# A change to a kernel

A Trainium2 kernel in Tile. Each change is traced through the code before it is run; then its result is given, and at the end why.

## The inputs

From the reference program:

~~~python
D_MODEL = 1024
BATCH = 1
SEQ = 1024
DEPTH = 1
DIFF_HEADS = 4
DIFF_HEAD_DIM = 64
DIFF_VAL_DIM = 2 * DIFF_HEAD_DIM
RET_HEADS = 4
RET_KEY_DIM = 64
RET_VAL_DIM = 128
D_FF = 256 * ((8 * D_MODEL // 3 + 255) // 256)
CONV_WIDTH = 3
Q_BLOCK = 128
RET_CHUNK = 128
NORM_EPS = 1e-6
SUBLN_EPS = 1e-5
SPLIT_SIZES = (
    DIFF_HEADS * DIFF_HEAD_DIM,
    DIFF_HEADS * DIFF_HEAD_DIM,
    DIFF_HEADS * DIFF_HEAD_DIM,
    DIFF_HEADS * DIFF_HEAD_DIM,
    DIFF_HEADS * DIFF_VAL_DIM,
    RET_HEADS * RET_KEY_DIM,
    RET_HEADS * RET_KEY_DIM,
    RET_HEADS * RET_VAL_DIM,
    RET_HEADS * RET_VAL_DIM,
    D_MODEL,
    D_MODEL,
)
D_IN = sum(SPLIT_SIZES)
kernel_name = 'hybrid_diffattn_retention_convffn'
_drawn_inputs = setup_inputs
def setup_inputs(seed: int = 0) -> dict:
    key = jax.random.key(seed)
    ks = jax.random.split(key, 20)
    L, D, F = DEPTH, D_MODEL, D_FF
    nrm = lambda k, shape, fan: jax.random.normal(k, shape, jnp.float32) * (fan ** -0.5)
    gain = lambda k, shape: 1.0 + 0.02 * jax.random.normal(k, shape, jnp.float32)
    return {
        'x': jax.random.normal(ks[0], (BATCH, SEQ, D), jnp.float32),
        'g_mix': gain(ks[1], (L, D)),
        'w_in': nrm(ks[2], (L, D, D_IN), D),
        'lam_q1': 0.1 * jax.random.normal(ks[3], (L, DIFF_HEAD_DIM), jnp.float32),
        'lam_k1': 0.1 * jax.random.normal(ks[4], (L, DIFF_HEAD_DIM), jnp.float32),
        'lam_q2': 0.1 * jax.random.normal(ks[5], (L, DIFF_HEAD_DIM), jnp.float32),
        'lam_k2': 0.1 * jax.random.normal(ks[6], (L, DIFF_HEAD_DIM), jnp.float32),
        'g_diff_sub': gain(ks[7], (L, DIFF_VAL_DIM)),
        'w_diff_proj': nrm(ks[8], (L, DIFF_HEADS * DIFF_VAL_DIM, D), DIFF_HEADS * DIFF_VAL_DIM),
        'w_ret_proj': nrm(ks[9], (L, RET_HEADS * RET_VAL_DIM, D), RET_HEADS * RET_VAL_DIM),
        'w_out': nrm(ks[10], (L, D, D), D),
        'g_ffn': gain(ks[11], (L, D)),
        'w_up': nrm(ks[12], (L, D, 2 * F), D),
        'conv_w': nrm(ks[13], (L, CONV_WIDTH, 2 * F), CONV_WIDTH),
        'conv_b': 0.01 * jax.random.normal(ks[14], (L, 2 * F), jnp.float32),
        'w_down': nrm(ks[15], (L, F, D), F),
        'g_final': gain(ks[16], (D,)),
    }
def setup_inputs(seed=0):
    import zlib
    import numpy as np
    out = dict(_drawn_inputs(seed))
    spreads = {}
    factors = {'lam_q1': 4.679,
     'lam_k1': 3.392,
     'lam_q2': 8.0,
     'g_diff_sub': 6.256,
     'g_ffn': 4.07,
     'conv_b': 8.0,
     'g_final': 2.861}
    for name, (base, spread) in spreads.items():
        noise = np.random.default_rng([zlib.crc32(name.encode()), seed]).standard_normal(out[name].shape)
        drawn = base * np.exp(spread * noise) if base else spread * noise
        out[name] = __import__('jax').numpy.asarray(drawn.astype(out[name].dtype))
    for name, factor in factors.items():
        out[name] = (out[name] * factor).astype(out[name].dtype)
    return out
~~~

## The kernel

This version passes the check below. Parts that the changes do not touch are left out, as marked.

~~~python
import math
from contextlib import ExitStack
import numpy as np
import concourse.bass as bass
import concourse.tile as tile
from concourse import mybir
from concourse._compat import with_exitstack
F32 = mybir.dt.float32
F32R = mybir.dt.float32r
AF = mybir.ActivationFunctionType
ALU = mybir.AluOpType
PSUM = bass.MemoryType.PSUM
P = 128
S = 1024
D = 1024
NST = S // P
KB = D // P
NH = 4
HD = 64
DV = 128
DFF = 2816
NF = DFF // P
EPS = 1e-6
SUB_EPS = 1e-5
LAM_INIT = 0.8 - 0.6 * math.exp(0.0)
MASKED = 1e30
ND = NH * HD
GAMMAS = (1.0 - 2.0 ** (-5.0 - np.arange(NH, dtype=np.float32))).astype(np.float32)
LOG_G = np.log(GAMMAS).astype(np.float32)
SLOPES = [2.0 ** (-8.0 * (h + 1.0) / NH) for h in range(NH)]
BUFS = {
    "h0": 8, "h1": 8, "vo": 6, "br": 9, "c": 4, "s": 6, "g": 1, "wraw": 2, "whi": 2, "wlo": 2, "at": 3, "kd": 2, "st": 2,
}
PAR_SUB = 2 * NF * 4
PAR_GAIN = PAR_SUB + 1
PAR_N = PAR_GAIN + 3 * KB
C_ID = 0
C_DT = C_ID + P
C_QD = C_DT + NH * P
C_KD = C_QD + 2 * P
C_ONE = C_KD + NH
C_N = C_ONE + P
O_Q1, O_Q2, O_K1, O_K2 = 0, ND, 2 * ND, 3 * ND
O_VA = 4 * ND
O_QR = O_VA + NH * DV
O_KR = O_QR + ND
O_VR = O_KR + ND
O_GR = O_VR + NH * DV
O_GA = O_GR + NH * DV
O_GT = O_GA + D
def _unit_columns(w, cols):
    k = w.shape[0] // P
    return w[:, cols].reshape(k, P, len(cols)).transpose(1, 0, 2).reshape(P, k * len(cols))
def _weights(w_in, w_diff, w_ret, w_out, w_up, w_down):
    units = {}
    out = []
    def add(name, block):
        units[name] = (sum(b.size for b in out), block.shape[1])
        out.append(block)
    def halves(name, w, lo):
        for kh in range(2):
            add((*name, kh), _unit_columns(w[kh * 512 : (kh + 1) * 512], np.arange(lo, lo + 256)))
# ... lines 63 to 74 left out
    blocks = [np.arange(j * P, (j + 1) * P) for j in range(KB)]
# ... lines 76 to 83 left out
    def quadrants(name, w, lo, hi):
        for q, (row, c) in enumerate(((lo, 0), (hi, 0), (lo, 512), (hi, 512))):
            add((*name, q), w[row * P : (row + 1) * P, c : c + 512])
# ... lines 87 to 110 left out
def hybrid_block(ctx: ExitStack, tc: tile.TileContext, units, xT, wall, lams, pars, consts, dist, out):
    nc = tc.nc
    one = ctx.enter_context(tc.tile_pool(name="one", bufs=1))
    tp = ctx.enter_context(tc.tile_pool(name="tp", bufs=2))
    dram = ctx.enter_context(tc.tile_pool(name="dram", bufs=1, space=bass.MemoryType.DRAM))
    small = ctx.enter_context(tc.tile_pool(name="small", bufs=4))
    def t4(tag, name, dt=F32, shape=(P, 1024)):
        return tp.tile(list(shape), dt, tag=tag, name=name, bufs=BUFS[tag])
    cst = one.tile([P, C_N], F32, name="cst")
    par = one.tile([P, PAR_N], F32, name="par")
# ... lines 121 to 123 left out
    eps = one.tile([P, 2], F32, name="eps")
    nc.vector.memset(eps[:, 0:1], EPS)
    nc.vector.memset(eps[:, 1:2], SUB_EPS)
    eps_n, eps_s = eps[:, 0:1], eps[:, 1:2]
    def gain(i, k):
        at = PAR_GAIN + i * KB + k
        return par[:, at : at + 1]
    def split(src, hi, lo, engine=nc.vector):
        nc.scalar.activation(hi, src, AF.Copy)
        engine.tensor_tensor(lo, src, hi.bitcast(F32), op=ALU.subtract)
    class Queue:
        last = None
        def load(self, out, in_):
            with tc.issue_after(self.last):
                inst = nc.sync.dma_start(out=out, in_=in_)
            self.last = inst.ins
        def load_unit(self, out, name):
            at, width = units[name]
            self.load(out, wall[at : at + P * width].rearrange("(p c) -> p c", p=P))
    queue = Queue()
    table = one.tile([P, 1], F32, name="table")
    def weight(name, tag=None, engine=nc.vector, parts=1):
        n = "_".join(map(str, name))
        at, width = units[name]
        raw = t4("wraw", f"raw_{n}")
# ... lines 149 to 160 left out
    def product(ps, terms):
        n = 3 * len(terms)
        i = 0
        for (wh, wl), (ah, al) in terms:
            for w, a in ((wh, ah), (wh, al), (wl, ah)):
                nc.tensor.matmul(ps, w, a, start=i == 0, stop=i == n - 1)
                i += 1
    def channel_major(ps, w, act, n, c):
        cs = slice(c * 512, (c + 1) * 512)
        product(ps, [(tuple(t[:, k * P : (k + 1) * P] for t in w), tuple(t[:, cs] for t in act(k))) for k in range(n)])
    hT = [[t4(f"h{e}", f"hT{e}_{k}", F32R) for k in range(KB)] for e in range(2)]
    def of_h(k):
        return [t[k] for t in hT]
    class Squares:
        def __init__(self, ssum, cs, name, engine=nc.gpsimd, last=1):
            self.ssum, self.n, self.cs, self.name, self.engine, self.last = ssum[:, cs], 0, cs, name, engine, last
        def add(self, src):
            self.n += 1
            if self.n == 1:
                nc.scalar.activation(self.ssum, src, AF.Square)
                return
            sq = t4("at", f"sq_{self.name}_{self.n}", shape=(P, self.cs.stop - self.cs.start))
            nc.scalar.activation(sq, src, AF.Square)
            engine = nc.vector if self.n > KB - self.last else self.engine
            engine.tensor_tensor(self.ssum, self.ssum, sq, op=ALU.add)
        def rstd(self, tiny):
            n = (self.cs.stop - self.cs.start) // P
            r = small.tile([P, 4], F32, tag="rst", name=f"rst_{self.name}", bufs=2)[:, :n]
            for i in range(n):
                nc.tensor.matmul(
                    tiny[:, i : i + 1], self.ssum[:, i * P : (i + 1) * P], ones[:, 0:1], start=True, stop=True
                )
            nc.scalar.activation(r, tiny[:, :n], AF.Sqrt, bias=eps_n, scale=1.0 / D)
            nc.vector.reciprocal(r, r)
            return r
    def across(r, ps, name):
        n = r.shape[1]
        diag = t4("at", f"diag_{name}", shape=(P, 512))
        for i in range(n):
            nc.vector.tensor_scalar(diag[:, i * P : (i + 1) * P], ident, r[:, i : i + 1], None, op0=ALU.mult)
        nc.tensor.matmul(ps, ones, diag[:, : n * P], start=True, stop=True)
        return ps
    with ExitStack() as first:
        pp = first.enter_context(tc.tile_pool(name="pp", bufs=2, space=PSUM))
        turn = [0]
        def psum(tags, name):
            turn[0] += 1
            return pp.tile([P, 512], F32, tag=tags[turn[0] % len(tags)], name=name)
        va = [t4("vo", f"va{h}", shape=(P, NST, DV)) for h in range(NH)]
        ssum = t4("g", "ssum")
        first_ps = [psum("gxbr", f"ps_va0_{i}")[:, 0:256] for i in range(NST)]
        squares = [Squares(ssum, slice(c * 512, (c + 1) * 512), f"x{c}") for c in range(2)]
# ... lines 213 to 237 left out
        def to_va(st, p, ps):
            for h in range(2 * p, 2 * p + 2):
                nc.scalar.activation(va[h][:, st, :], ps[:, h % 2 * DV : (h % 2 + 1) * DV], AF.Copy)
# ... lines 241 to 243 left out
        rows = [across(rst_x[c], psum("r", f"row_x{c}"), f"x{c}") for c in range(2)]
# ... lines 245 to 258 left out
        def normalize(src, h, k, cs, g, row, dst, helper):
            nc.vector.scalar_tensor_tensor(h, src, gain(g, k), row, op0=ALU.mult, op1=ALU.mult)
            nc.scalar.activation(dst[0][k][:, cs], h, AF.Copy)
            helper.tensor_tensor(dst[1][k][:, cs], h, dst[0][k][:, cs].bitcast(F32), op=ALU.subtract)
# ... lines 263 to 277 left out
        nlam = one.tile([P, 1], F32, name="nlam")
        lsum = one.tile([P, 2], F32, name="lsum")
# ... lines 280 to 285 left out
        def row_major(name, dst, tags):
            w = [weight((*name, kh)) for kh in range(2)]
            for st in range(NST):
# ... lines 289 to 299 left out
                nc.scalar.activation(dst(st), ps, AF.Copy)
        def gemm(name, tags, nm, done, engine=nc.vector):
            w = weight(name, engine=engine)
            for c in range(2):
                ps = psum(tags, f"ps{nm}_{c}")
                channel_major(ps, w, of_h, KB, c)
                done(slice(c * 512, (c + 1) * 512), ps)
        oa = []
        ssq_a = one.tile([P, NST * NH], F32, name="ssq_a")
# ... lines 309 to 314 left out
            def queries(cs, ps):
                for q, a, b in ((qs[0], low, top), (qs[1], top, low)):
                    nc.scalar.activation(q[a, cs], ps[a], AF.Copy, scale=sc)
                    nc.vector.scalar_tensor_tensor(
                        q[b, cs], ps[a], sc, q[a, cs].bitcast(F32), op0=ALU.mult, op1=ALU.subtract
                    )
            def keys(cs, ps):
                for (kh, kl), a in zip(ks, (low, top)):
                    for b in (low, top):
                        nc.scalar.activation(kh[b, cs], ps[a], AF.Copy)
                    for b in (low, top):
                        nc.vector.tensor_tensor(kl[b, cs], ps[a], kh[a, cs].bitcast(F32), op=ALU.subtract)
# ... lines 327 to 329 left out
        def attention(h, qs, ks):
            oa.append(t4("vo", f"oa{h}", shape=(P, NST, DV)))
            for i in (3, 7, 6, 5, 4, 2, 1, 0):
                width = (i + 1) * P
                row = small.tile([P, 9], F32, tag="row", name=f"row{h}_{i}")
# ... lines 335 to 379 left out
        def retention_queries_keys(p):
            def queries(cs, ps):
                nc.vector.tensor_tensor(
                    rq[p][:, cs].rearrange("p (c s) -> p c s", c=4), ps.rearrange("p (c s) -> p c s", c=4),
                    qd_c[:, p].broadcast_to([P, 4, P]), op=ALU.mult,
                )
            def keys(cs, ps):
                nc.scalar.activation(rk[p][:, cs], ps, AF.Copy)
            gemm(("qr", p), "g", f"qr{p}", queries, nc.gpsimd)
            gemm(("kr", p), "g", f"kr{p}", keys, nc.gpsimd)
        sgr = []
        def retention_gate(h):
            t = t4("br" if h < 2 else "s", f"sgr{h}")
            def silu(cs, ps):
                nc.scalar.activation(t[:, cs], ps, AF.Sigmoid)
                nc.vector.tensor_tensor(t[:, cs], t[:, cs], ps, op=ALU.mult)
            gemm(("gr", h), "g", f"gr{h}", silu)
            sgr.append(t)
# ... lines 398 to 407 left out
        gd = one.tile([P, 1], F32, name="gd")
        nc.vector.tensor_scalar(gd, par[:, PAR_SUB : PAR_SUB + 1], 1.0 - LAM_INIT, None, op0=ALU.mult)
        def branch(o, ssq, of, nm, tags, finish):
            r = one.tile([P, NST * NH], F32, name=f"rstd_{nm}")
            nc.scalar.activation(r, ssq, AF.Sqrt, bias=eps_s, scale=1.0 / DV)
            nc.vector.reciprocal(r, r)
            for i in range(4):
                ri = r[:, i * 8 : (i + 1) * 8].rearrange("p (a b) -> p a b", b=1)
                nc.vector.tensor_tensor(o[i], o[i], ri.broadcast_to([P, 8, DV]), op=ALU.mult)
            res = []
            for h in range(NH):
                hi, lo = (t4(tags[h], f"{nm}{e}{h}", F32R) for e in range(2))
                for c in range(2):
                    pt = psum("b", f"pt{nm}{h}_{c}")
                    for k in range(4):
                        st = 4 * c + k
                        nc.tensor.transpose(pt[:, k * P : (k + 1) * P], of(h, st), ident)
                    cs = slice(c * 512, (c + 1) * 512)
                    finish(h, pt, hi[:, cs], lo[:, cs], cs)
                res.append((hi, lo))
            return res
        def finish_a(h, pt, hi, lo, cs):
            nc.scalar.activation(hi, pt, AF.Copy, scale=gd)
            nc.vector.scalar_tensor_tensor(lo, pt, gd, hi.bitcast(F32), op0=ALU.mult, op1=ALU.subtract)
        vr = [t4("vo", f"vr{i}", shape=(P, 2, 512)) for i in range(4)]
        aT = branch(oa, ssq_a, lambda h, st: oa[h][:, st, :], "a", ("c", "c", "br", "s"), finish_a)
        for p in range(2):
            row_major(("vr", p), lambda st: vr[st // 2][:, st % 2, p * 256 : (p + 1) * 256], "gx")
        orr = []
        ssq_r = one.tile([P, NST * NH], F32, name="ssq_r")
        state = None
        qz = t4("g", "qz", shape=(P, 2, 2, 2, P))
        nc.gpsimd.memset(qz, 0.0)
        for c in range(NST):
            cs = slice(c * P, (c + 1) * P)
            q = qz[:, c % 2]
            for p in range(2):
                for e, rows in ((0, low), (1, top)):
                    nc.gpsimd.tensor_copy(q[rows, p, e, :], rq[p][rows, cs])
            v = vr[c // 2][:, c % 2, :]
            heads = [(h, h // 2, slice((h % 2) * HD, (h % 2 + 1) * HD), slice(h * DV, (h + 1) * DV)) for h in range(NH)]
            pst = psum("r", f"pst{c}")
            for p in range(2):
                nc.tensor.matmul(
                    pst[:, p * 256 : (p + 1) * 256], rk[p][:, cs], q[:, p].rearrange("p e s -> p (e s)"), start=True, stop=True
                )
            sc = t4("at", f"rs{c}", shape=(P, 512))
            nc.vector.tensor_tensor(sc, pst, cst[:, C_DT : C_DT + NH * P], op=ALU.mult)
            po = psum("r", f"por{c}")
            for h, p, rows, hs in heads:
                nc.tensor.matmul(po[:, hs], sc[:, hs], v[:, hs], start=True, stop=c == 0)
                if c:
                    nc.tensor.matmul(po[:, hs], q[:, p, h % 2, :], state[:, p, :], start=False, stop=True)
            if c % 2 == 0:
                orr.append(t4("vo", f"or{c}", shape=(P, 2 * NH, DV)))
            od = orr[c // 2][:, c % 2 * NH : (c % 2 + 1) * NH, :]
            nc.vector.tensor_copy(od.rearrange("p h d -> p (h d)"), po)
            for h in range(NH):
                jk = t4("kd", f"jkr{c}_{h}", shape=(P, DV))
                nc.scalar.activation(jk, od[:, h, :], AF.Square, accum_out=ssq_r[:, c * NH + h : c * NH + h + 1])
            if c + 1 == NST:
                break
            pk = psum("r", f"pk{c}")[:, 0:256]
            for p in range(2):
                nc.tensor.transpose(pk[:, p * P : (p + 1) * P], rk[p][:, cs], ident)
            kd = t4("kd", f"kd{c}", shape=(P, 256))
            nc.vector.tensor_tensor(
                kd.rearrange("p (h d) -> p h d", h=NH), pk.rearrange("p (h d) -> p h d", h=NH),
                kd_c.broadcast_to([P, NH, HD]), op=ALU.mult,
            )
            pu = psum("r", f"pu{c}")
            for p in range(2):
                vs = slice(p * 256, (p + 1) * 256)
                nc.tensor.matmul(pu[:, vs], kd[:, p * P : (p + 1) * P], v[:, vs], start=True, stop=True)
            new = t4("st", f"state{c}", shape=(P, 2, DV))
            for h, p, rows, hs in heads:
                if c:
                    nc.vector.scalar_tensor_tensor(
                        new[rows, p, :], state[rows, p, :], math.exp(float(LOG_G[h]) * P), pu[rows, hs], op0=ALU.mult, op1=ALU.add
                    )
                else:
                    nc.vector.tensor_copy(new[rows, p, :], pu[rows, hs])
            state = new
        for h in range(2, NH):
            retention_gate(h)
        def gated(j, names, b, g):
            gemm((names[0], j), "gx", f"{names[0]}{j}", lambda cs, ps: nc.scalar.activation(g[:, cs], ps, AF.Sigmoid))
            w = weight((names[1], j))
            for c in range(2):
                cs = slice(c * 512, (c + 1) * 512)
                ps = psum("gx", f"ps{names[1]}{j}_{c}")
                channel_major(ps, w, lambda k: b[k], NH, c)
                nc.vector.tensor_tensor(g[:, cs], g[:, cs], ps, op=ALU.mult)
        merged = [t4("br" if j < 5 else "s" if j < 7 else "vo", f"merged{j}") for j in range(KB)]
        for j in range(KB):
            gated(j, ("ga", "pa"), aT, merged[j])
        def finish_r(h, pt, hi, lo, cs):
            y = t4("at", f"y{h}_{cs.start}", shape=(P, 512))
            nc.vector.tensor_tensor(y, pt, sgr[h][:, cs], op=ALU.mult)
            split(y, hi, lo)
        rT = branch(orr, ssq_r, lambda h, st: orr[st // 2][:, st % 2 * NH + h, :], "r", ("c", "c", "br", "br"), finish_r)
        for j in range(KB):
            g = t4("s", f"gr{j}")
            gated(j, ("gt", "pr"), rT, g)
            nc.gpsimd.tensor_tensor(merged[j], merged[j], g, op=ALU.add)
    pq = ctx.enter_context(tc.tile_pool(name="pq", bufs=4, space=PSUM, reuse_waits="tile"))
    PARTS = (1, 2, 6, 5, 7, 3, 4)
    first_half, second_half = slice(0, 512), slice(512, S)
    def bank(tag, name):
        return pq.tile([P, 512], F32, tag=tag, name=name)
    def form(tag, src, name, engine=nc.vector):
        t = t4(tag, name, F32R)
        split(src, t[:, 0:512], t[:, 512:], engine)
        return t
    def part(ps, ws, acts, start, stop, cols=slice(0, 512)):
        n = 3 * len(ws)
        i = 0
        for (w, at), a in zip(ws, acts):
            for x, y in ((0, 0), (0, 512), (512, 0)):
                nc.tensor.matmul(
                    ps[:, cols], w[:, x + at : x + at + P], a[:, y + cols.start : y + cols.stop],
                    start=start and i == 0, stop=stop and i == n - 1, skip_group_check=True,
                )
                i += 1
    def sub(out, a, b, engine=nc.gpsimd):
        engine.tensor_tensor(out, a, b, op=ALU.subtract)
    def plus(out, a, b, engine=nc.gpsimd):
        engine.tensor_tensor(out, a, b, op=ALU.add)
    n_forms = [0]
    def weight_form(src, name, engine=nc.vector):
        n_forms[0] += 1
        return form(("whi", "wlo")[n_forms[0] % 2], src, name, engine)
    class Resident:
        def __init__(self, name, first, second):
            self.name, self.tags = name, (first, second)
            self.u, self.v = {}, {}
        def load(self, k, q):
            tiles = (self.u, self.v)[q % 2]
            if q < 2:
                tiles[k] = t4(self.tags[q][k], f"{self.name}{'uv'[q]}{k}")
            queue.load_unit(tiles[k][:, q // 2 * 512 : q // 2 * 512 + 512], (self.name, k, q))
        def __call__(self, p, k):
            if p == 1:
                self.load(k, 0)
                return self.u[k][:, 0:512]
            if p == 2:
                self.load(k, 1)
                self.load(k, 2)
                sub(self.u[k][:, 0:512], self.u[k][:, 0:512], self.u[k][:, 512:])
                return self.v[k][:, 0:512]
            u, v = self.u[k], self.v[k]
            if p == 6:
                self.load(k, 3)
                s2 = t4("at", f"{self.name}s2_{k}", shape=(P, 512))
                sub(s2, v[:, 512:], u[:, 0:512], nc.vector)
                plus(u[:, 512:], u[:, 512:], v[:, 512:])
                sub(v[:, 0:512], v[:, 0:512], s2)
                return s2
            return {5: u[:, 512:], 7: u[:, 0:512], 3: v[:, 0:512], 4: v[:, 512:]}[p]
    def seven_parts(name, n, weights, acts, tag, evict, tails=(), before=(), loads=()):
        a = b = None
        for p in PARTS:
            if p in before:
                before[p]()
            if p == 1:
                a = [bank("a", f"{name}_a{d}") for d in range(4)]
            if p in (2, 5):
                b = [bank("b", f"{name}_b{p}_{d}") for d in range(4)]
            ps = a if p in (1, 6, 7, 4) else b
            n_last, columns = tails[p] if p in tails else (0, [slice(0, 512)])
            ws, las = [], []
            for k in range(n):
                w = weight_form(weights(p, k), f"w{name}{p}_{k}")
                act = form(tag, acts(p, k), f"a{name}{p}_{k}")
                if k < n - n_last:
                    for d in range(4):
                        part(ps[d], [(w, d * P)], [act], p in (1, 2, 5) and k == 0, k == n - 1)
                else:
                    ws.append(w)
                    las.append(act)
            if p in loads:
                loads[p]()
            for cols in columns:
                for d in range(4):
                    if ws:
                        part(ps[d], [(w, d * P) for w in ws], las, False, True, cols)
                    evict(p, d, ps[d], cols)
    HK = KB // 2
    x2, x2_saved = [], []
    t12 = [t4("br", f"t12_{k}") for k in range(HK)]
    def merged_side(p, k):
        b11, b12 = (merged[k][:, c] for c in (first_half, second_half))
        b21, b22 = (merged[k + HK][:, c] for c in (first_half, second_half))
        t1, t2 = t12[k][:, 0:512], t12[k][:, 512:]
        if p == 2:
            sub(t1, b12, b11, nc.vector)
            sub(t2, b22, t1, nc.vector)
            sub(b12, b22, b12)
        if p == 6:
            sub(b21, b21, t2)
        return {1: b11, 2: b21, 6: t2, 5: t1, 7: b12, 3: b22, 4: b21}[p]
    TARGET = {
        1: (0, first_half, 0), 2: (0, first_half, 1), 6: (0, second_half, 0), 5: (4, second_half, 0),
        7: (4, second_half, 1), 3: (0, second_half, 1), 4: (4, first_half, 1),
    }
    def into(x, squares, complete=None):
        def evict(p, d, ps, cols):
            block, cs, done = TARGET[p]
            y = x[block + d]
            cs = slice(cs.start + cols.start, cs.start + cols.stop)
            plus(y[:, cs], y[:, cs], ps[:, cols], nc.vector)
            if done:
                for sq in squares:
                    if sq.cs.start < cs.stop and cs.start < sq.cs.stop:
                        sq.add(y[:, sq.cs])
                if complete:
                    complete(block + d, cs)
        return evict
    def load_x2(tag, blocks):
        def go():
            for d in blocks:
                x2.append(t4(tag, f"x2_{d}"))
                x2_saved.append(dram.tile([P, S], F32, name=f"x2_saved{d}"))
                queue.load(x2[d], xT[d * P : (d + 1) * P, :])
        return go
    n1, n2 = second_half, first_half
    SIDES = {1: "h1", 2: "br", 5: "br", 6: "h0", 7: "h0", 3: "c", 4: "h1"}
    sides = {}
    def side(p, k, src):
        sides[p, k] = form("br" if (p, k) == (3, HK - 1) else SIDES[p], src, f"f{p}_{k}")
    def normalize_x2(k, cs, row):
        nc.vector.scalar_tensor_tensor(x2[k][:, cs], x2[k][:, cs], gain(1, k), row, op0=ALU.mult, op1=ALU.mult)
    def norm_row(sq):
        r = sq.rstd(bank("b", f"tiny_{sq.name}"))
        return across(r, bank("b", f"row_{sq.name}")[:, : sq.cs.stop - sq.cs.start], sq.name)
    ssum = t4("g", "ssum2")
    squares = [Squares(ssum, cs, f"f{i}", nc.vector, 4) for i, cs in enumerate((first_half, second_half))]
    EARLY = 4
    early_raw = []
    def raw_up(name, f, tag, note=""):
        t = t4(tag, f"raw_{name}{f}{note}")
        queue.load_unit(t, (name, f))
        return t
    def before_part_3():
        for f in range(EARLY):
            early_raw.append(raw_up("zg", f, "c", "e"))
    rows = {}
    def before_part_4():
        rows[1] = norm_row(squares[1])
        for k in range(HK):
            normalize_x2(k, n1, rows[1])
            side(1, k, x2[k][:, n1])
    tc.keep_in_program_order(nc.scalar.activation(table, eps_n, AF.Sqrt))
    seven_parts(
        "wo", HK, Resident("wo", ["wraw", "wraw", "h0", "h0"], ["h0"] * HK), merged_side, "vo",
        into(x2, squares, lambda d, cs: nc.sync.dma_start(out=x2_saved[d][:, cs], in_=x2[d][:, cs])),
        tails={p: (2, [slice(0, 512)]) for p in (3, 4)},
        before={3: before_part_3, 4: before_part_4}, loads={1: load_x2("s", range(4)), 5: load_x2("h1", range(4, KB))},
    )
    cw = par[:, 0 : 8 * NF].rearrange("p (s f c) -> p s f c", s=2, c=4)
    def up_part(ps, p, w, start, stop):
        part(ps, [(w, k * P) for k in range(HK)], [sides[p, k] for k in range(HK)], start, stop)
    def up_first(f, raw, engine=nc.vector):
        a = bank("a", f"up_a{f}")
        z = t4("vo", f"zg_{f}")
        up_part(a, 1, weight_form(raw[:, 0:512], f"wf1_{f}", engine), True, True)
        nc.scalar.activation(z[:, n1], a, AF.Copy)
        return a, z
    def up_second(f, raw, z, engine=nc.vector):
        b = bank("b", f"up_b{f}")
        up_part(b, 2, weight_form(raw[:, 512:], f"wf2_{f}", engine), True, True)
        plus(z[:, n1], z[:, n1], b, nc.vector)
    def up_fifth(f, s1):
        b = bank("b", f"up_c{f}")
        up_part(b, 5, weight_form(s1, f"wf5_{f}"), True, True)
        return b
    def up_rest(f, raw_g, raw_u, a, zg, b=None, before=lambda p: None):
        a11, a12, a21, a22 = raw_g[:, 0:512], raw_g[:, 512:], raw_u[:, 0:512], raw_u[:, 512:]
        sub(a11, a11, a21)
        s2 = t4("at", f"s2_{f}", shape=(P, 512))
        sub(s2, a22, a11)
        plus(a21, a21, a22)
        sub(a12, a12, s2)
        s1, s3, s4 = a21, a11, a12
        before(6)
        up_part(a, 6, weight_form(s2, f"wf6_{f}"), False, True)
        nc.scalar.activation(zg[:, n2], a, AF.Copy)
        if b is None:
            b = up_fifth(f, s1)
        zu = t4("vo", f"zu_{f}")
        nc.scalar.activation(zu[:, n2], b, AF.Copy)
        before(7)
        up_part(a, 7, weight_form(s3, f"wf7_{f}"), False, True)
        plus(zu[:, n2], zu[:, n2], a, nc.vector)
        before(3)
        up_part(b, 3, weight_form(s4, f"wf3_{f}"), False, True)
        plus(zg[:, n2], zg[:, n2], b, nc.vector)
        before(4)
        up_part(a, 4, weight_form(a22, f"wf4_{f}"), False, True)
        nc.scalar.activation(zu[:, n1], a, AF.Copy)
        return zg, zu
    def conv(z, side, f):
        y = t4("s", f"y{side}_{f}")
        t = cw[:, side, f, :]
        nc.scalar.activation(y, z, AF.Identity, bias=t[:, 3:4], scale=t[:, 2:3])
        nc.vector.scalar_tensor_tensor(y[:, 2:], z[:, : S - 2], t[:, 0:1], y[:, 2:], op0=ALU.mult, op1=ALU.add)
        nc.vector.scalar_tensor_tensor(y[:, 1:], z[:, : S - 1], t[:, 1:2], y[:, 1:], op0=ALU.mult, op1=ALU.add)
        return y
    FK = NF // 2
    saved = {}
    def save(p, k, src):
        saved[p, k] = dram.tile([P, 512], F32, name=f"act{p}_{k}")
        nc.sync.dma_start(out=saved[p, k], in_=src)
    even = [None]
    def gate(f, z):
        yg, yu = (conv(z[i], i, f) for i in range(2))
        nc.scalar.activation(yg, yg, AF.Silu)
        nc.vector.tensor_tensor(yg, yg, yu, op=ALU.mult)
        k = f // 2
        if f % 2 == 0:
            even[0] = yg
            save(1, k, yg[:, first_half])
            return
        b11, b12 = even[0][:, first_half], even[0][:, second_half]
        b21, b22 = yg[:, first_half], yg[:, second_half]
        save(2, k, b21)
        save(3, k, b22)
        ta, tb = t4("s", f"ta{k}"), t4("s", f"tb{k}")
        t1, t2, t3, t4n = ta[:, 0:512], ta[:, 512:], tb[:, 0:512], tb[:, 512:]
        sub(t1, b12, b11)
        sub(t2, b22, t1)
        sub(t3, b22, b12)
        sub(t4n, b21, t2)
        for p, t in ((5, t1), (6, t2), (7, t3), (4, t4n)):
            save(p, k, t)
    rows[0] = norm_row(squares[0])
    started = [up_first(f, early_raw[f], nc.gpsimd) for f in range(EARLY)]
    for k in range(HK):
        normalize_x2(HK + k, n1, rows[1])
        side(2, k, x2[HK + k][:, n1])
    for f in range(EARLY):
        up_second(f, early_raw[f], started[f][1], nc.gpsimd)
    row_sb = t4("at", "row_sb", shape=(P, 512))
    nc.scalar.activation(row_sb, rows[0], AF.Copy)
    fifth = []
    for k in range(HK):
        b11, b12, b22 = x2[k][:, n1], x2[k][:, n2], x2[HK + k][:, n2]
        normalize_x2(k, n2, rows[0])
        t1 = t4("at", f"t1_{k}", shape=(P, 512))
        sub(t1, b12, b11, nc.vector)
        side(5, k, t1)
        nc.scalar.activation(b22, b22, AF.Copy, scale=gain(1, HK + k))
        nc.gpsimd.tensor_tensor(b22, b22, row_sb, op=ALU.mult)
        sub(b11, b22, t1, nc.vector)
        sub(b12, b22, b12)
    for f in range(EARLY):
        raw = raw_up("zu", f, "wraw", "e")
        plus(raw[:, 0:512], raw[:, 0:512], raw[:, 512:])
        fifth.append(up_fifth(f, raw[:, 0:512]))
    def other_sides(p):
        for k in range(HK):
            if p == 6:
                side(6, k, x2[k][:, n1])
            if p == 7:
                side(7, k, x2[k][:, n2])
            if p == 3:
                side(3, k, x2[HK + k][:, n2])
            if p == 4:
                t = t4("at", f"t4_{k}", shape=(P, 512))
                sub(t, x2[HK + k][:, n1], x2[k][:, n1])
                side(4, k, t)
    def raws(f):
        return [raw_up(n, f, t) for n, t in zip(("zg", "zu"), ("g", "c") if f % 2 == 0 else ("wraw", "wraw"))]
    loaded = {0: raws(0)}
    waiting = None
    for f in range(NF):
        if f + 1 < NF:
            loaded[f + 1] = raws(f + 1)
        raw_g, raw_u = loaded.pop(f)
        if f < EARLY:
            z = up_rest(f, raw_g, raw_u, *started[f], fifth[f], other_sides if f == 0 else lambda p: None)
        else:
            a, zg = up_first(f, raw_g)
            up_second(f, raw_g, zg)
        if waiting:
            gate(*waiting)
        if f >= EARLY:
            z = up_rest(f, raw_g, raw_u, a, zg)
        waiting = f, z
    gate(*waiting)
    tc.keep_in_program_order(nc.scalar.activation(table, eps_n, AF.Sqrt))
    x3 = []
    def load_x3(blocks):
        def go():
            for d in blocks:
                x3.append(t4("vo" if d < 6 else "s", f"x3_{d}"))
                queue.load(x3[d], x2_saved[d])
        return go
    n_acts = [0]
    def gated_side(p, k):
        tag = ("wraw", "g", "wraw")[n_acts[0] % 3]
        n_acts[0] += 1
        t = t4(tag, f"act{p}_{k}_in")[:, 0:512]
        queue.load(t, saved[p, k])
        return t
    ssum = t4("s", "ssum3")
    columns = [slice(0, 256), slice(256, 512)]
    squares = [Squares(ssum, cs, f"y{i}", nc.gpsimd, 4) for i, cs in enumerate((*columns, second_half))]
    def finish(i):
        cs = squares[i].cs
        n = cs.stop - cs.start
        row = norm_row(squares[i])
        row_sb = t4("at", f"row_y{i}", shape=(P, n))
        nc.scalar.activation(row_sb, row, AF.Copy)
        for d in (4, 0, 5, 1, 6, 2, 7, 3):
            y = x3[d][:, cs]
            if d < 3:
                nc.scalar.activation(y, y, AF.Copy, scale=gain(2, d))
                nc.gpsimd.tensor_tensor(y, y, row_sb, op=ALU.mult)
            else:
                nc.vector.scalar_tensor_tensor(y, y, gain(2, d), row, op0=ALU.mult, op1=ALU.mult)
            nc.sync.dma_start(out=out[d * P : (d + 1) * P, cs], in_=y)
    up = [["h1"] * 4 + ["br"] * 4 + ["h0"] * 3, ["h0"] + ["br"] * 4 + ["h0"] * 4 + ["br", "h1"]]
    seven_parts(
        "wd", FK, Resident("wd", *up), gated_side, "c", into(x3, squares), tails={4: (3, columns)},
        before={4: lambda: finish(2)}, loads={1: load_x3(range(4)), 5: load_x3(range(4, KB))},
    )
    finish(0)
    finish(1)
def arrange(inputs):
    a = {k: np.asarray(v) for k, v in inputs.items()}
    units, blocks = _weights(a["w_in"][0], a["w_diff_proj"][0], a["w_ret_proj"][0], a["w_out"][0], a["w_up"][0], a["w_down"][0])
    wall = np.concatenate([b.ravel() for b in blocks])
    lams = np.concatenate([a[n].reshape(HD) for n in ("lam_q1", "lam_k1", "lam_q2", "lam_k2")])
    lams = np.ascontiguousarray(np.broadcast_to(lams[None], (P, 4 * HD)))
    taps = np.concatenate([a["conv_w"][0], a["conv_b"]], axis=0)
    taps = taps.reshape(4, 2, NF, P).transpose(3, 1, 2, 0).reshape(P, 8 * NF)
    gains = np.stack([g.reshape(KB, P) for g in (a["g_mix"], a["g_ffn"], a["g_final"])])
    gains = gains.transpose(2, 0, 1).reshape(P, 3 * KB)
    pars = np.ascontiguousarray(np.concatenate([taps, a["g_diff_sub"].reshape(P, 1), gains], axis=1))
    consts, dist = _constants()
# ... lines 849 to 853 left out
def build(units, arrays):
    import concourse.bacc as bacc
    nc = bacc.Bacc("TRN2", target_bir_lowering=False, num_devices=1)
    args = [nc.dram_tensor(f"in_{n}", a.shape, mybir.dt.from_np(a.dtype), kind="ExternalInput").ap() for n, a in arrays.items()]
    out = nc.dram_tensor("out_0", (D, S), F32, kind="ExternalOutput").ap()
    with tile.TileContext(nc, schedule_with_timeline_sim=True) as tc:
        hybrid_block(tc, units, *args, out)
    return nc
def kernel(**inputs):
    from concourse.bass_utils import run_bass_kernel_spmd
    units, arrays = arrange(inputs)
    nc = build(units, arrays)
    r = run_bass_kernel_spmd(nc, [{f"in_{n}": a for n, a in arrays.items()}], core_ids=[0])
    return np.ascontiguousarray(r.results[0]["out_0"].T).reshape(1, S, D)
~~~

## The check

Each version is built for the chip and then run in the instruction-level simulator with its race detector on. The run must end, and the outputs must be finite and agree with the reference within bounds. A version can fail by a data race, a semaphore race, a deadlock, NaN or inf, wrong values, a read of memory that it has not written, or a refusal by the build. The simulator fills memory that was never written with NaN and refuses most reads of bytes that still belong to an earlier tile. Tile gives a tile its slot at its first write; tiles of one tag take their slots in the order in which the code first writes them, while other ready work may be reordered; a deadlock over slots is found when the kernel is built. The race detector takes semaphore waits and drains, with what follows from them, as order. Queue order serves between TensorE's matmuls and transposes, except in the row-tile case below; on another engine it does not order a compute instruction's write after an earlier compute instruction's read, whatever the distance. It also counts as data races, when nothing orders them, two engines on one PSUM bank and 32-partition quadrant, reads included; two matmuls from different row tiles of one tiling mode into one bank and quadrant; and two Pool instructions in which different Q7 cores both read or both write the same 16 partitions, the cores being counted from each operand's start partition. A wait on an engine's compute instruction covers its earlier compute instructions. Most reads of SBUF or PSUM bytes last written under another tensor's name are refused, padding included.

## Change 1, to the kernel above

~~~diff
--- before.py
+++ after.py
@@ -506,12 +506,20 @@
             nc.vector.tensor_tensor(y, pt, sgr[h][:, cs], op=ALU.mult)
             split(y, hi, lo)
         rT = branch(orr, ssq_r, lambda h, st: orr[st // 2][:, st % 2 * NH + h, :], "r", ("c", "c", "br", "br"), finish_r)
-        for j in range(KB):
+        HK = KB // 2
+        t12 = []
+        for j in (0, 4, 1, 5, 2, 6, 3, 7):
             g = t4("s", f"gr{j}")
             gated(j, ("gt", "pr"), rT, g)
-            nc.gpsimd.tensor_tensor(merged[j], merged[j], g, op=ALU.add)
+            nc.vector.tensor_tensor(merged[j], merged[j], g, op=ALU.add)
+            if j >= HK:
+                b11, b12, b22 = merged[j - HK][:, 0:512], merged[j - HK][:, 512:], merged[j][:, 512:]
+                t12.append(t4("vo", f"t12_{j - HK}"))
+                t1, t2 = t12[-1][:, 0:512], t12[-1][:, 512:]
+                nc.vector.tensor_tensor(t1, b12, b11, op=ALU.subtract)
+                nc.vector.tensor_tensor(t2, b22, t1, op=ALU.subtract)
+                nc.gpsimd.tensor_tensor(b12, b22, b12, op=ALU.subtract)
     pq = ctx.enter_context(tc.tile_pool(name="pq", bufs=4, space=PSUM, reuse_waits="tile"))
-    PARTS = (1, 2, 6, 5, 7, 3, 4)
     first_half, second_half = slice(0, 512), slice(512, S)
     def bank(tag, name):
         return pq.tile([P, 512], F32, tag=tag, name=name)
@@ -538,35 +546,58 @@
         n_forms[0] += 1
         return form(("whi", "wlo")[n_forms[0] % 2], src, name, engine)
     class Resident:
-        def __init__(self, name, first, second):
-            self.name, self.tags = name, (first, second)
-            self.u, self.v = {}, {}
+        def __init__(self, name, first, second, sums):
+            self.name, self.tags, self.sums = name, (first, second), sums
+            self.tiles = ({}, {})
+            self.s24 = {}
         def load(self, k, q):
-            tiles = (self.u, self.v)[q % 2]
+            tiles = self.tiles[q % 2]
             if q < 2:
                 tiles[k] = t4(self.tags[q][k], f"{self.name}{'uv'[q]}{k}")
             queue.load_unit(tiles[k][:, q // 2 * 512 : q // 2 * 512 + 512], (self.name, k, q))
+        def sum2(self, k):
+            u, v = (t[k] for t in self.tiles)
+            self.s24[k] = t4(self.sums, f"{self.name}s2_{k}", shape=(P, 512))
+            sub(self.s24[k], v[:, 512:], u[:, 0:512], nc.vector)
+            return self.s24[k]
+    class Loaded(Resident):
+        def __call__(self, p, k):
+            u, v = (t[k] for t in self.tiles)
+            if p == 6:
+                sub(u[:, 0:512], u[:, 0:512], u[:, 512:], nc.vector)
+                return self.sum2(k)
+            if p == 5:
+                plus(u[:, 512:], u[:, 512:], v[:, 512:], nc.vector)
+                return u[:, 512:]
+            if p == 3:
+                sub(self.s24[k], v[:, 0:512], self.s24[k], nc.vector)
+                return self.s24[k]
+            return {1: u[:, 0:512], 7: u[:, 0:512], 2: v[:, 0:512], 4: v[:, 512:]}[p]
+    class Streamed(Resident):
         def __call__(self, p, k):
             if p == 1:
                 self.load(k, 0)
-                return self.u[k][:, 0:512]
+                return self.tiles[0][k][:, 0:512]
             if p == 2:
                 self.load(k, 1)
                 self.load(k, 2)
-                sub(self.u[k][:, 0:512], self.u[k][:, 0:512], self.u[k][:, 512:])
-                return self.v[k][:, 0:512]
-            u, v = self.u[k], self.v[k]
+                return self.tiles[1][k][:, 0:512]
+            u, v = (t[k] for t in self.tiles)
             if p == 6:
                 self.load(k, 3)
-                s2 = t4("at", f"{self.name}s2_{k}", shape=(P, 512))
-                sub(s2, v[:, 512:], u[:, 0:512], nc.vector)
-                plus(u[:, 512:], u[:, 512:], v[:, 512:])
-                sub(v[:, 0:512], v[:, 0:512], s2)
-                return s2
-            return {5: u[:, 512:], 7: u[:, 0:512], 3: v[:, 0:512], 4: v[:, 512:]}[p]
-    def seven_parts(name, n, weights, acts, tag, evict, tails=(), before=(), loads=()):
+                sub(u[:, 0:512], u[:, 0:512], u[:, 512:], nc.vector)
+                return self.sum2(k)
+            if p == 5:
+                plus(u[:, 512:], u[:, 512:], v[:, 512:], nc.vector)
+                return u[:, 512:]
+            if p == 7:
+                sub(v[:, 0:512], v[:, 0:512], v[:, 512:], nc.vector)
+            if p == 3:
+                plus(v[:, 0:512], v[:, 0:512], u[:, 0:512], nc.vector)
+            return {7: u[:, 0:512], 3: v[:, 0:512], 4: v[:, 512:]}[p]
+    def seven_parts(name, order, n, weights, acts, tag, evict, tails=(), before=(), loads=()):
         a = b = None
-        for p in PARTS:
+        for p in order:
             if p in before:
                 before[p]()
             if p == 1:
@@ -578,7 +609,7 @@
             ws, las = [], []
             for k in range(n):
                 w = weight_form(weights(p, k), f"w{name}{p}_{k}")
-                act = form(tag, acts(p, k), f"a{name}{p}_{k}")
+                act = form(tag(p, k), acts(p, k), f"a{name}{p}_{k}")
                 if k < n - n_last:
                     for d in range(4):
                         part(ps[d], [(w, d * P)], [act], p in (1, 2, 5) and k == 0, k == n - 1)
@@ -592,20 +623,14 @@
                     if ws:
                         part(ps[d], [(w, d * P) for w in ws], las, False, True, cols)
                     evict(p, d, ps[d], cols)
-    HK = KB // 2
     x2, x2_saved = [], []
-    t12 = [t4("br", f"t12_{k}") for k in range(HK)]
     def merged_side(p, k):
         b11, b12 = (merged[k][:, c] for c in (first_half, second_half))
         b21, b22 = (merged[k + HK][:, c] for c in (first_half, second_half))
         t1, t2 = t12[k][:, 0:512], t12[k][:, 512:]
-        if p == 2:
-            sub(t1, b12, b11, nc.vector)
-            sub(t2, b22, t1, nc.vector)
-            sub(b12, b22, b12)
-        if p == 6:
-            sub(b21, b21, t2)
-        return {1: b11, 2: b21, 6: t2, 5: t1, 7: b12, 3: b22, 4: b21}[p]
+        if p == 5:
+            sub(t2, b21, t2)
+        return {1: b11, 2: b21, 6: t2, 5: t1, 7: b12, 3: b22, 4: t2}[p]
     TARGET = {
         1: (0, first_half, 0), 2: (0, first_half, 1), 6: (0, second_half, 0), 5: (4, second_half, 0),
         7: (4, second_half, 1), 3: (0, second_half, 1), 4: (4, first_half, 1),
@@ -623,13 +648,6 @@
                 if complete:
                     complete(block + d, cs)
         return evict
-    def load_x2(tag, blocks):
-        def go():
-            for d in blocks:
-                x2.append(t4(tag, f"x2_{d}"))
-                x2_saved.append(dram.tile([P, S], F32, name=f"x2_saved{d}"))
-                queue.load(x2[d], xT[d * P : (d + 1) * P, :])
-        return go
     n1, n2 = second_half, first_half
     SIDES = {1: "h1", 2: "br", 5: "br", 6: "h0", 7: "h0", 3: "c", 4: "h1"}
     sides = {}
@@ -640,29 +658,37 @@
     def norm_row(sq):
         r = sq.rstd(bank("b", f"tiny_{sq.name}"))
         return across(r, bank("b", f"row_{sq.name}")[:, : sq.cs.stop - sq.cs.start], sq.name)
-    ssum = t4("g", "ssum2")
-    squares = [Squares(ssum, cs, f"f{i}", nc.vector, 4) for i, cs in enumerate((first_half, second_half))]
-    EARLY = 4
-    early_raw = []
+    ssum = t4("vo", "ssum2")
+    squares = [Squares(ssum, cs, f"f{i}", nc.vector) for i, cs in enumerate((first_half, second_half))]
+    AHEAD = 3
     def raw_up(name, f, tag, note=""):
         t = t4(tag, f"raw_{name}{f}{note}")
         queue.load_unit(t, (name, f))
         return t
-    def before_part_3():
-        for f in range(EARLY):
-            early_raw.append(raw_up("zg", f, "c", "e"))
     rows = {}
-    def before_part_4():
+    def before_part_2():
         rows[1] = norm_row(squares[1])
         for k in range(HK):
             normalize_x2(k, n1, rows[1])
             side(1, k, x2[k][:, n1])
+    def before_part_4():
+        for k in range(HK):
+            normalize_x2(HK + k, n1, rows[1])
+            side(2, k, x2[HK + k][:, n1])
     tc.keep_in_program_order(nc.scalar.activation(table, eps_n, AF.Sqrt))
+    wo = Loaded("wo", ["g", "wraw", "wraw", "h0"], ["h0"] * HK, "h0")
+    for q in (0, 2, 1, 3):
+        for k in range(HK):
+            wo.load(k, q)
+    for d in range(KB):
+        x2.append(t4("h1" if d < HK else "s", f"x2_{d}"))
+        x2_saved.append(dram.tile([P, S], F32, name=f"x2_saved{d}"))
+        queue.load(x2[d], xT[d * P : (d + 1) * P, :])
+    first_raw = [raw_up("zg", f, ("wraw", "wraw", "h0")[f], "e") for f in range(AHEAD)]
     seven_parts(
-        "wo", HK, Resident("wo", ["wraw", "wraw", "h0", "h0"], ["h0"] * HK), merged_side, "vo",
+        "wo", (1, 6, 5, 7, 3, 2, 4), HK, wo, merged_side, lambda p, k: "h0" if p == 1 and k < 2 else "c",
         into(x2, squares, lambda d, cs: nc.sync.dma_start(out=x2_saved[d][:, cs], in_=x2[d][:, cs])),
-        tails={p: (2, [slice(0, 512)]) for p in (3, 4)},
-        before={3: before_part_3, 4: before_part_4}, loads={1: load_x2("s", range(4)), 5: load_x2("h1", range(4, KB))},
+        tails={p: (2, [slice(0, 512)]) for p in (3, 2, 4)}, before={2: before_part_2, 4: before_part_4},
     )
     cw = par[:, 0 : 8 * NF].rearrange("p (s f c) -> p s f c", s=2, c=4)
     def up_part(ps, p, w, start, stop):
@@ -683,11 +709,12 @@
         return b
     def up_rest(f, raw_g, raw_u, a, zg, b=None, before=lambda p: None):
         a11, a12, a21, a22 = raw_g[:, 0:512], raw_g[:, 512:], raw_u[:, 0:512], raw_u[:, 512:]
-        sub(a11, a11, a21)
+        engine = nc.gpsimd if b else nc.vector
+        sub(a11, a11, a21, engine)
         s2 = t4("at", f"s2_{f}", shape=(P, 512))
-        sub(s2, a22, a11)
-        plus(a21, a21, a22)
-        sub(a12, a12, s2)
+        sub(s2, a22, a11, engine)
+        plus(a21, a21, a22, engine)
+        sub(a12, a12, s2, engine)
         s1, s3, s4 = a21, a11, a12
         before(6)
         up_part(a, 6, weight_form(s2, f"wf6_{f}"), False, True)
@@ -741,29 +768,25 @@
         for p, t in ((5, t1), (6, t2), (7, t3), (4, t4n)):
             save(p, k, t)
     rows[0] = norm_row(squares[0])
-    started = [up_first(f, early_raw[f], nc.gpsimd) for f in range(EARLY)]
+    started = {f: up_first(f, first_raw[f]) for f in range(AHEAD)}
+    up_second(0, first_raw[0], started[0][1])
+    t1 = []
     for k in range(HK):
-        normalize_x2(HK + k, n1, rows[1])
-        side(2, k, x2[HK + k][:, n1])
-    for f in range(EARLY):
-        up_second(f, early_raw[f], started[f][1], nc.gpsimd)
-    row_sb = t4("at", "row_sb", shape=(P, 512))
-    nc.scalar.activation(row_sb, rows[0], AF.Copy)
-    fifth = []
-    for k in range(HK):
+        normalize_x2(k, n2, rows[0])
+        t1.append(t4("at", f"t1_{k}", shape=(P, 512)))
+        sub(t1[k], x2[k][:, n2], x2[k][:, n1], nc.vector)
+        side(5, k, t1[k])
+        if k < AHEAD - 1:
+            up_second(k + 1, first_raw[k + 1], started[k + 1][1])
+        normalize_x2(HK + k, n2, rows[0])
         b11, b12, b22 = x2[k][:, n1], x2[k][:, n2], x2[HK + k][:, n2]
-        normalize_x2(k, n2, rows[0])
-        t1 = t4("at", f"t1_{k}", shape=(P, 512))
-        sub(t1, b12, b11, nc.vector)
-        side(5, k, t1)
-        nc.scalar.activation(b22, b22, AF.Copy, scale=gain(1, HK + k))
-        nc.gpsimd.tensor_tensor(b22, b22, row_sb, op=ALU.mult)
-        sub(b11, b22, t1, nc.vector)
+        sub(b11, b22, t1[k], nc.vector)
         sub(b12, b22, b12)
-    for f in range(EARLY):
-        raw = raw_up("zu", f, "wraw", "e")
-        plus(raw[:, 0:512], raw[:, 0:512], raw[:, 512:])
-        fifth.append(up_fifth(f, raw[:, 0:512]))
+    fifth = {}
+    for f in range(AHEAD):
+        raw = raw_up("zu", f, "c", "e")
+        plus(raw[:, 0:512], raw[:, 0:512], raw[:, 512:], nc.vector)
+        fifth[f] = up_fifth(f, raw[:, 0:512])
     def other_sides(p):
         for k in range(HK):
             if p == 6:
@@ -773,28 +796,24 @@
             if p == 3:
                 side(3, k, x2[HK + k][:, n2])
             if p == 4:
-                t = t4("at", f"t4_{k}", shape=(P, 512))
-                sub(t, x2[HK + k][:, n1], x2[k][:, n1])
-                side(4, k, t)
-    def raws(f):
-        return [raw_up(n, f, t) for n, t in zip(("zg", "zu"), ("g", "c") if f % 2 == 0 else ("wraw", "wraw"))]
-    loaded = {0: raws(0)}
-    waiting = None
+                t4k = x2[HK + k][:, n1]
+                sub(t4k, t4k, x2[k][:, n1])
+                side(4, k, t4k)
+    z = {}
     for f in range(NF):
-        if f + 1 < NF:
-            loaded[f + 1] = raws(f + 1)
-        raw_g, raw_u = loaded.pop(f)
-        if f < EARLY:
-            z = up_rest(f, raw_g, raw_u, *started[f], fifth[f], other_sides if f == 0 else lambda p: None)
-        else:
-            a, zg = up_first(f, raw_g)
-            up_second(f, raw_g, zg)
-        if waiting:
-            gate(*waiting)
-        if f >= EARLY:
-            z = up_rest(f, raw_g, raw_u, a, zg)
-        waiting = f, z
-    gate(*waiting)
+        raw_g, raw_u = raw_up("zg", f, "wraw"), raw_up("zu", f, "wraw")
+        def before(p):
+            if f == 0:
+                other_sides(p)
+            elif p == 7:
+                gate(f - 1, z.pop(f - 1))
+        z[f] = up_rest(f, raw_g, raw_u, *started.pop(f), fifth.pop(f, None), before)
+        g = f + AHEAD
+        if g < NF:
+            raw = raw_up("zg", g, ("g", "c")[f % 2], "e")
+            started[g] = up_first(g, raw)
+            up_second(g, raw, started[g][1])
+    gate(NF - 1, z.pop(NF - 1))
     tc.keep_in_program_order(nc.scalar.activation(table, eps_n, AF.Sqrt))
     x3 = []
     def load_x3(blocks):
@@ -805,14 +824,14 @@
         return go
     n_acts = [0]
     def gated_side(p, k):
-        tag = ("wraw", "g", "wraw")[n_acts[0] % 3]
+        tag = ("wraw", "g", "wraw", "c")[n_acts[0] % 4]
         n_acts[0] += 1
         t = t4(tag, f"act{p}_{k}_in")[:, 0:512]
         queue.load(t, saved[p, k])
         return t
     ssum = t4("s", "ssum3")
     columns = [slice(0, 256), slice(256, 512)]
-    squares = [Squares(ssum, cs, f"y{i}", nc.gpsimd, 4) for i, cs in enumerate((*columns, second_half))]
+    squares = [Squares(ssum, cs, f"y{i}", nc.vector) for i, cs in enumerate((*columns, second_half))]
     def finish(i):
         cs = squares[i].cs
         n = cs.stop - cs.start
@@ -829,7 +848,7 @@
             nc.sync.dma_start(out=out[d * P : (d + 1) * P, cs], in_=y)
     up = [["h1"] * 4 + ["br"] * 4 + ["h0"] * 3, ["h0"] + ["br"] * 4 + ["h0"] * 4 + ["br", "h1"]]
     seven_parts(
-        "wd", FK, Resident("wd", *up), gated_side, "c", into(x3, squares), tails={4: (3, columns)},
+        "wd", (1, 2, 6, 5, 7, 3, 4), FK, Streamed("wd", *up, "h1"), gated_side, lambda p, k: "c", into(x3, squares), tails={4: (3, columns)},
         before={4: lambda: finish(2)}, loads={1: load_x3(range(4)), 5: load_x3(range(4, KB))},
     )
     finish(0)
~~~

### Trace

1. Hunks in order.
- Second `gated` loop: order 0,4,1,5,2,6,3,7. The add moves to vector. Four `t12_*` tiles go in tag `vo` (was `br`), and t1, t2 and b12 are formed there.
- `Resident` splits into `Loaded` and `Streamed`. The sums become persistent tiles `s24[k]` under tag `sums`.
- `seven_parts`: takes `order`; `tag` becomes a function.
- `merged_side`: part 4 now comes from t2.
- Setup: `ssum2` moves to `vo`, AHEAD is 3, and there are hooks before parts 2 and 4. All `wo` units, `x2` and `first_raw` load up front.
- `wo` call: order (1,6,5,7,3,2,4), acts in `h0` or `c`.
- `up_rest` engines, the start of the up phase, and the main loop over `z`, `started`, `fifth`.
- `gated_side` tags, `Squares` engine, and the `wd` call with `Streamed` and sums in `h1`.

2. Is the algebra of the `wo` product kept? Activations: t1 = b12−b11, t2 = b22−t1, b12 becomes b22−b12. At part 5 t2 becomes b21−t2. Part 6 has already formed its act from the old t2, and part 4 comes last, so it reads b21−t2 as before. Weights: at part 6 u0 = a11−a21 and s2 = a22−u0. At part 5 u1 = a21+a22, and at part 3 s24 = a12−s2. These are the old values, since quadrant 2 goes to `u[:, 512:]` and quadrant 1 to `v[:, 0:512]`. Values hold.

3. Do the PSUM accumulations survive the new order? `a` runs 1, 6, 7, 4 with start at part 1. `b` is taken at 5, part 3 adds to it, and it is taken again at 2 with start. `TARGET` done flags: 7 finishes blocks 4–7 second half, 3 finishes 0–3 second half, 2 finishes 0–3 first half, 4 finishes 4–7 first half. `squares[1]` is complete before `before_part_2`. Consistent.

4. Can the four `b` banks of part 2 be had? `rows[1]` sits in one `b` slot from `before_part_2` until the `normalize_x2(HK + k, n1, rows[1])` of `before_part_4`. Bank b2_3 therefore waits for those four vector instructions. They write in place and need only `rows[1]` and second halves that were finished by part 7, so they are ready while part 2 waits. Nothing in them depends on part 2, so this place resolves.

5. Slots of `vo` (6): `merged7`, `t12_0..3`, `ssum2` make 6, the `orr` tiles being dead after the transposes of `branch`. It fits exactly.

6. Slots of `h0` (8). Before `seven_parts`, the 8 `hT0` tiles end their life with the last `gated`. Then `wo = Loaded("wo", ["g", "wraw", "wraw", "h0"], ["h0"] * HK, "h0")` with HK = 4:
- q=0: u0 in `g`, u1 and u2 in `wraw` (both slots), u3 in `h0` (1).
- q=2: second halves of the same tiles, no new slot.
- q=1: v0, v1, v2, v3 in `h0` (5).
- q=3: second halves.
- `first_raw`: f=0 and f=1 in `wraw`, f=2 in `h0` (6).
- part 1: acts k=0 and k=1 in `h0` (8).

7. Does part 6 find room for its sums? `self.s24[k] = t4(self.sums, ...)` takes one `h0` tile for each k, four in all. Each is last read at part 3: `sub(self.s24[k], v[:, 0:512], self.s24[k], nc.vector)`, followed by its form. So all four are live from part 6 through part 3. v0..v3 are live until part 4 (`4: v[:, 512:]`), and u3 until part 7 (`7: u[:, 0:512]`). Ignoring `first_raw[2]` and the acts altogether, the demand when `s24[3]` is first written is u3 + 4 v + 4 s24 = 9 tiles for 8 slots. With `first_raw[2]` it is 10. The (P, 512) shape of the sums gives no relief, since a tag's slots are all sized for its largest tile.

8. Could u3 be released before `s24[3]` is written, by reordering? Its last reader is the weight form of part 7, k=3. `weight_form` counts: part 1 is forms 1–4, part 6 is 5–8, part 5 is 9–12, part 7 is 13–16. Form 16 has `n_forms % 2` = 0, which is tag `whi`. Form 8 (part 6, k=3) is also `whi`. Tiles of one tag are first written in code order, so form 16 follows form 8, and form 8 reads `s24[3]`. Also `s24[3]` itself reads u3. The v tiles are released later still, at part 4, forms 25–28, also behind form 8. The s24 tiles are released at part 3, forms 17–20, likewise behind form 8. Hence `s24[3]` waits for a slot that only instructions behind `s24[3]` can give back. That is a cycle on every schedule.

9. Is there an earlier cycle? `first_raw[0]` needs a `wraw` slot, both held by u1 and u2 until part 7. `Queue.load` places each load behind the previous one with `tc.issue_after(self.last)`, so `first_raw[2]` is behind `first_raw[1]`, which waits for the second `wraw` slot. `first_raw[2]` is in `h0` and is written in code before the part 1 acts. By tag order the act for part 1, k=0 comes after it. Part 7's weight forms need `whi`/`wlo` slots, two each. Forms 1 to 4 fill them, and form 1 is freed only by part 1's matmuls, which need that act. So part 1 already cannot begin: part 1 → act in `h0` → `raw_zg2e` → `raw_zg1e` → a slot of u1 or u2 → part 7 → part 1. This is met before the shortage of step 7. Either one alone suffices.

10. Remaining places, briefly. Main loop, `vo`: at `up_rest(1)` the live tiles are zg0, zu0, zg1, zg2, zg3, zu1, six of six, with `gate(0)` following at `before(7)`. It fits. Bank `a` holds at most 4. Bank `b` in the preamble: `rows[0]`, then three `fifth` banks, with `up_b3` taking the fourth. It fits. `engine = nc.gpsimd if b else nc.vector` tests a tile's truth value; no printed line defines it, so nothing rests on it. The new vector operands start at partition 0, and the Pool subtracts touch no PSUM, which the Trainium skill's PSUM page forbids to GpSimd.

11. Were the changed waits covered elsewhere? Tile derives the semaphores from tile accesses, and the in-place updates of `x2[HK + k][:, n1]` for part 4 come after side 2 was formed and before side 4 is formed. No unordered pair shows up there.

12. Weighing: steps 7 and 8 give nine live tiles in an eight-slot tag, with release only behind the blocked write. Step 9 gives a cycle through the load queue even sooner. Both are slot cycles found while the kernel is being scheduled, before any simulation, so no value or race fault can precede them. The forecast is a deadlock over slots at the build.

Verdict before the run: it deadlocks (chance of passing: 4 in 100).

### Result

The version deadlocked.

~~~text
DeadlockException: Deadlock detected!
Tile awo6_2_5645 (needed by I-5646, InstActivation from kernel.py::132) is waiting for a slot of tag 'c' of pool 'tp' (bufs=4); all of that tag's slots are held by awo1_2_5560, awo1_3_5578, awo6_0_5603, awo6_1_5624.
Tile raw_zg0e_5511 (needed by I-5512, InstDMACopy from kernel.py::138) is waiting for a slot of tag 'wraw' of pool 'tp' (bufs=2); all of that tag's slots are held by wou1_5465, wou2_5467.
If the tiles on a line above must be live at the same time, raise bufs= for their tag or give some of them another tag.
  line 884, in kernel: nc = build(units, arrays)
  line 878, in build: with tile.TileContext(nc, schedule_with_timeline_sim=True) as tc:
~~~

## Trying a fix

Step 9's queue cycle: `raw_zg0e_5511` waits on `wou1_5465` and `wou2_5467`. `awo1_2`, `awo1_3`, `awo6_0` and `awo6_1` fill the four `c` slots behind unstarted part 1, stopping `awo6_2_5645`. Step 7's `h0` shortage lies behind it; the repair mends both.

~~~diff
--- before.py
+++ after.py
@@ -677,5 +677,5 @@
             side(2, k, x2[HK + k][:, n1])
     tc.keep_in_program_order(nc.scalar.activation(table, eps_n, AF.Sqrt))
-    wo = Loaded("wo", ["g", "wraw", "wraw", "h0"], ["h0"] * HK, "h0")
+    wo = Loaded("wo", ["g", "wraw", "wraw", "h0"], ["h0"] * HK, "br")
     for q in (0, 2, 1, 3):
         for k in range(HK):
@@ -685,5 +685,5 @@
         x2_saved.append(dram.tile([P, S], F32, name=f"x2_saved{d}"))
         queue.load(x2[d], xT[d * P : (d + 1) * P, :])
-    first_raw = [raw_up("zg", f, ("wraw", "wraw", "h0")[f], "e") for f in range(AHEAD)]
+    first_raw = [raw_up("zg", f, ("h0", "wraw", "wraw")[f], "e") for f in range(AHEAD)]
     seven_parts(
         "wo", (1, 6, 5, 7, 3, 2, 4), HK, wo, merged_side, lambda p, k: "h0" if p == 1 and k < 2 else "c",
~~~

The `h0` load now precedes the two that wait for `wraw`, so part 1's acts get slots: u3, four v, `raw_zg0e` and two acts fill eight. In `br`, `merged0` to `merged4` plus four sums fill nine, and the sums die at part 3, before side 2. Both counts are exact. The main risk is a later fault still hidden, such as bank `b` around part 2; its wait appears resolvable. Chance of passing: 82 in 100.

The patched version passed the check.

The patched version passed, so both named slot faults are absent from it; it was not run on a chip. It cures the build fault by two changes of tag and adds no line that orders work. The new loop order, the three early loads and the kept sums all remain; four `br` slots are the price. The two edits ran together, so the need for the `br` edit is shown by step 7's count, not by a run.

## Why change 1 failed

Two rules decide the case. Tiles of one tag are first written in code order, as stated with the check, and `tc.issue_after(self.last)` chains the loads in code order too. Together they tie a later `h0` tile to a load that waits for `wraw`. The second fault rests on the slot count: tiles that must live together cannot outnumber `bufs`.

Before the change, `before_part_3` made the early loads in tag `c`, after parts 1, 2, 6, 5 and 7, and each sum lasted one part, in `at`.

On a chip. The build stops while the instructions are being ordered, so no program exists and nothing reaches a chip.

The trace in hindsight. Step 9 decided it: the message prints the `wraw` end of its chain. The links through the load queue to the `h0` acts are read from the code, and the full `c` tag follows from the stopped part 1.

Steps 7 and 8 name a second cycle, which the message does not report. The patched version lacks it, since the sums are in `br`: `h0` then carries u3, four v tiles, one early load and two acts, eight in all. That the second cycle alone would stop the build was not run.

The truth test `if b` that step 10 left open also stands in the patched version, as do the bank counts of steps 4 and 10.

To carry over. When loads on one chained queue are moved earlier, check for each whether its slot is freed only by work that needs a load further down the chain, or a tile written after such a load in that load's tag. When short-lived tiles become ones kept across parts, recount their tag at its fullest point.
